# A change to a kernel

A Trainium2 kernel in raw Bass. Each change is traced through the code before it is run; then its result is given, and at the end why.

## The inputs

From the reference program:

~~~python
D_MODEL = 1024
BATCH = 1
SEQ = 512
DEPTH = 2
DEC_BATCH = 8
DEC_SEQ = 16
PAST_LEN = 256
CHUNK = 64
Q_BLOCK = 128
EPS = 1e-6
FOX_HEADS = 6
FOX_DIM = 64
FOX_W = FOX_HEADS * FOX_DIM
DSA_HEADS = 4
DSA_DIM = 64
DSA_W = DSA_HEADS * DSA_DIM
IDX_HEADS = 8
IDX_DIM = 32
TOPK_MAX = 256
MLA_HEADS = 6
MLA_Q_LORA = 256
MLA_KV_LORA = 128
MLA_NOPE = 64
MLA_ROPE = 32
MLA_V = 64
MLA_W = MLA_HEADS * MLA_V
ROPE_THETA = 10000.0
REL_BUCKETS = 32
REL_MAX_DIST = 128
D_FF = -(-8 * D_MODEL // (3 * 256)) * 256
IN_SPLITS = (FOX_W, FOX_W, FOX_W, FOX_HEADS,
             DSA_W, DSA_DIM, DSA_DIM, IDX_HEADS * IDX_DIM, IDX_DIM, IDX_HEADS,
             MLA_Q_LORA, MLA_KV_LORA, MLA_ROPE)
D_IN = sum(IN_SPLITS)
kernel_name = 'hybrid_streaming_encoder_step'
~~~

The reference program's inputs, by name, type and shape:

~~~text
x_prompt: float32 [1, 512, 1024]
x_sample: float32 [8, 16, 1024]
cache_fox_k: float32 [2, 8, 256, 6, 64]
cache_fox_v: float32 [2, 8, 256, 6, 64]
cache_fox_logf: float32 [2, 8, 256, 6]
cache_dsa_k: float32 [2, 8, 256, 64]
cache_dsa_v: float32 [2, 8, 256, 64]
cache_idx_k: float32 [2, 8, 256, 32]
cache_mla_ckv: float32 [2, 8, 256, 128]
cache_mla_kpe: float32 [2, 8, 256, 32]
rel_bias: float32 [32, 4]
norm_mix: float32 [2, 1024]
w_in: float32 [2, 1024, 2254]
fox_gq: float32 [2, 64]
fox_gk: float32 [2, 64]
fox_bf: float32 [2, 6]
dsa_gq: float32 [2, 64]
dsa_gk: float32 [2, 64]
idx_gk: float32 [2, 32]
mla_gqa: float32 [2, 256]
mla_wqb: float32 [2, 256, 576]
mla_gqn: float32 [2, 64]
mla_gqr: float32 [2, 32]
mla_gkv: float32 [2, 128]
mla_gkr: float32 [2, 32]
mla_wkvb: float32 [2, 128, 768]
mla_gkn: float32 [2, 64]
w_fox_out: float32 [2, 384, 1024]
w_dsa_out: float32 [2, 256, 1024]
w_mla_out: float32 [2, 384, 1024]
w_gate: float32 [2, 1024, 3072]
w_o: float32 [2, 1024, 1024]
norm_ffn: float32 [2, 1024]
w_ffn_in: float32 [2, 1024, 5632]
w_ffn_out: float32 [2, 2816, 1024]
~~~

## The kernel

This version passes the check below. Parts that the changes do not touch are left out, as marked.

~~~python
from contextlib import ExitStack
import concourse.bass as bass
from concourse import mybir
F32 = mybir.dt.float32
F32R = mybir.dt.float32r
BF16 = mybir.dt.bfloat16
ALU = mybir.AluOpType
ACT = mybir.ActivationFunctionType
AX = mybir.AxisListType
P = 128
D, DEPTH, SEQ, DECB, DECT, PAST = 1024, 2, 512, 8, 16, 256
FH, DH, MH, IH = 6, 4, 6, 8
HD, IDM, ROPE = 64, 32, 32
QL, KVL = 256, 128
DFF = 2816
TT = (SEQ + DECB * DECT) // P
PT_TILES = SEQ // P
NTOK = TT * P
HALF = NTOK // 2
KD = D // P
MD = HD + ROPE
# ... lines 22 to 24 left out
PAD = -K_SAMPLE % 8
# ... lines 26 to 89 left out
I_FOX, I_MLA, I_DSA = 0, len(FOX_ITEMS), len(FOX_ITEMS) + len(MLA_ITEMS)
ALL_ITEMS = FOX_ITEMS + MLA_ITEMS + DSA_ITEMS
N_ITEMS = len(ALL_ITEMS)
I_FOXS, I_MLAS, I_DSAS = I_MLA - DECB, I_DSA - DECB, N_ITEMS - DECB
# ... lines 94 to 96 left out
SIDE = [[] for _ in range(N_ITEMS + 6)]
# ... lines 98 to 105 left out
for _t in range(TT):
    SIDE[I_FOXS + 2 + _t].append(("mla_turn", _t))
    SIDE[I_FOXS + 1 + _t].append(("mla_norm", _t))
    SIDE[I_FOXS + _t].append(("mla_expand", _t))
    SIDE[I_FOXS - 1 + _t].append(("mla_latent", _t))
for _n in range(len(IX_JOBS)):
    SIDE[_n - _n % 2].append(("index", _n))
    SIDE[_n - _n % 2 + 1].append(("index_sum", _n))
for _n in range(len(PICKS)):
# ... lines 115 to 121 stand in the diff
_JOBS_OF = {"foxs_out": 1, "mlas_out": 1, "dsas_out": 1, "mla_streams": 1, "mla_turn": 4, "mla_absorb": 2, "mla_expand": 4, "mlas_keys": 2, "mla_latent": 1,
            "index": 1}
JOB, JOBS = {}, 0
DSA_ORDER = [TT - 1] + list(range(PT_TILES))
for _part, _jobs in ([(("dsa", _t), 2) for _t in DSA_ORDER] + [(("gate_sums", 0), 2), (("gate_past", 0), 1), (("weights", 0), 1)]
                     + [_part for _b in range(DECB) for _part in
                        [(("fox", _b - 2), 2)] * (0 <= _b - 2 < TT)]
                     + [(_p, 3 if _p == ("mla_expand", TT - 1) else _JOBS_OF[_p[0]]) for _side in SIDE for _p in _side if _p[0] in _JOBS_OF]):
    JOB[_part] = JOBS
# ... lines 131 to 136 left out
for _n, _item in enumerate(ALL_ITEMS):
    _sum += GATE_WEIGHT[_item[0]]
    while (len(GATE_AT) + 1 - GATE_FIRST) * _total <= (GATE_HALVES - GATE_FIRST) * _sum:
        GATE_AT.append(_n - _n % 2 if _n < I_FOXS else _n + 1 - _n % 2 if I_MLA <= _n < I_MLAS - 4
                       else _n + (_n == I_MLAS - 3))
assert len(GATE_AT) == GATE_HALVES
GATE_KEPT = 6
GATES_IN = [[_k for _k in range(GATE_HALVES) if GATE_AT[_k] == _n] for _n in range(N_ITEMS + 6)]
NORMED = [0]
for _item in ALL_ITEMS:
# ... lines 147 to 163 stand in the diff
}
ROOT, ROOT_WIDTHS = {}, []
for _part, _w in ([(("dsa", _t), 6) for _t in range(TT)] + [(("fox", _t), 12) for _t in range(TT)]
                  + [(("latent", _t), 3) for _t in range(TT)]
                  + [(_p, {"mla_expand": 18, "mlas_keys": 12}[_p[0]]) for _side in SIDE for _p in _side
                     if _p[0] in ("mla_expand", "mlas_keys")]):
# ... lines 170 to 173 left out
    def __init__(self, sem, per_layer=0, credit=0):
        self.sem, self.per_layer, self.credit = sem, per_layer, credit
    def at(self, layer, n):
        return layer * self.per_layer + (self.credit + n)
def build_program(nc, io):
    ctx = ExitStack()
    with ctx:
        def sig(name, per_layer=0, credit=0):
            return Signal(ctx.enter_context(nc.semaphore(name)), per_layer, credit)
# ... lines 183 to 201 left out
        def home(name, shape, dt=F32, of=None, off=0):
            at = r_pool + HOME[of or name] + off
            width = 2 if dt == BF16 else 4
            for n in shape[1:]:
                width *= n
            assert at + width <= nc.sbuf_usable_end, name
            return place(name, shape, at, dt)
# ... lines 209 to 234 left out
        xn = home("xn", [P, 2, D])
# ... lines 236 to 240 left out
        relb = home("relb", [P, P])
# ... lines 242 to 256 left out
        p_qk = home("p_qk", [P, TT, 768])
        p_m = home("p_m", [P, TT, 416])
        p_v = home("p_v", [P, TT, 390])
        p_d = home("p_d", [P, TT, 384])
# ... lines 261 to 274 left out
        cumt = home("cumt", [102, SEQ])
# ... lines 276 to 279 left out
        qz = home("qz", [P, 2, FH // 2, 96])
# ... lines 281 to 283 left out
        gate_past = [home(f"gate_past{k}", [120, PAST], BF16) for k in range(2)]
        cum_new = home("cum_new", [102, P])
        gate_new = home("gate_new", [102, P], BF16)
        vc = [home(f"vc{k}", [P, 2, FH * HD], F32, "vc", 3072 * k) for k in range(2)]
        kpe = home("kpe", [P, TT, ROPE])
        ropet = home("ropet", [P, 2, MH, ROPE])
# ... lines 290 to 296 stand in the diff
        av = home("av", [P, 2, P])
# ... lines 298 to 312 stand in the diff
        xt0 = home("xt0", [P, NTOK])
        xt13 = home("xt13", [P, 3, NTOK])
        relu = home("relu", [P, 2, 512])
        pen = home("pen", [P, 1152])
        sdec = home("sdec", [P, PAD + PAST + P])
        iktb = home("iktb", [P, 2, PAST])
        relus = home("relus", [P, 4, PAST + P])
        wz = home("wz", [P, DECB, P])
        zi = home("zi", [P, 2, P])
        expd = home("expd", [P, IH, DECT])
        bias = home("bias", [P, DH, 512])
# ... lines 324 to 338 left out
        ps = ctx.enter_context(nc.psum_tensor("ps", [P, 8, 512], F32))
# ... lines 340 to 366 left out
        it_scores, it_max, it_exp, it_sum, it_tr, it_pt, it_pv, it_out = (
            sig(n, N_ITEMS) for n in ("it_scores", "it_max", "it_exp", "it_sum", "it_tr", "it_pt", "it_pv", "it_out"))
        it_norm = sig("it_norm", NORMED[-1])
        tp_done, tp_out = sig("tp_done", JOBS), sig("tp_out", JOBS)
        dsa_ready, fox_ready, latent_ready = (sig(n, TT) for n in ("dsa_ready", "fox_ready", "latent_ready"))
        heads_ready, lat_ready, wkt_in = sig("heads_ready", TT), sig("lat_ready", DECB), sig("wkt_in", 16)
# ... lines 373 to 379 stand in the diff
        qz_ready, qzm_ready, zd_ready = (sig(n, DECB) for n in ("qz_ready", "qzm_ready", "zd_ready"))
        zi_ready, weights_ready, wz_ready = sig("zi_ready", 1), sig("weights_ready", 1), sig("wz_ready", 1)
        ix_done, ix_relu, ix_dec = (sig(n, DECB) for n in ("ix_done", "ix_relu", "ix_dec"))
# ... lines 383 to 385 left out
        dve_tick, pe_tick, pool_tick, sp_tick = (sig(n) for n in ("dve_tick", "pe_tick", "pool_tick", "sp_tick"))
        def rows_bcast(ap, n):
            return bass.AP(tensor=ap.tensor, offset=ap.offset, ap=[list(ap.ap[0]), [0, n]] + [list(x) for x in ap.ap[1:]])
# ... lines 389 to 403 left out
        SCALE = {"fox": HD ** -0.5, "mla": MD ** -0.5, "dsa": HD ** -0.5}
# ... lines 405 to 428 left out
        block = ctx.enter_context(nc.Block())
        def own_wait(eng, tick):
            eng.sem_inc(tick.sem, 1)
        @block.sync
        def _(sp):
            row = norm_row[:, :]
            strips = bass.AP(tensor=row.tensor, offset=row.offset, ap=[[32 * row.ap[0][0], 4], [1, D // 4]])
            sp.dma_start(strips, io["norms"][0].rearrange("(a n) -> a n", a=4)).then_inc(gnorm_in.sem, 16)
            sp.dma_start(onehot[:, :], io["onehot"]).then_inc(tab_in.sem, 16)
            sp.dma_start(relb[:, :], io["rel_bias"]).then_inc(tab_in.sem, 16)
            sp.dma_start(x_sb[:, 0, :], x_rows[0]).then_inc(x0_in[0].sem, 16)
            sp.dma_start(consts[:, 0:P], io["consts"][:, 0:P]).then_inc(ident_in.sem, 16)
            sp.dma_start(x_sb[:, 1, :], x_rows[1]).then_inc(x0_in[1].sem, 16)
            for L in range(DEPTH):
                def chunk(c, slot, width=1024, layer=L):
                    sp.wait_ge(lo_made.sem, lo_made.at(layer, c - 1))
                    own_wait(sp, sp_tick)
# ... lines 446 to 449 left out
                if L == 0:
# ... lines 451 to 455 left out
                    sp.dma_start(consts[:, P:NCONST], io["consts"][:, P:NCONST]).then_inc(const_in.sem, 16)
                def past(name, b):
# ... lines 458 to 460 left out
                for c in range(4 if L else 2, C_GATE):
                    chunk(c, c % 2, 2 * GROUPS[c // 4][1])
                    if c == 3 and L == 0:
                        load_gains(0)
                        sp.dma_start(masks_f32[:, :], io["masks"]).then_inc(masks_in.sem, 16)
                    if c == 8:
                        sp.wait_ge(w_used.sem, w_used.at(L, 2))
                        own_wait(sp, sp_tick)
                        sp.dma_start(lf_past[:, :, :, :], io["cache_fox_logf"][L]).then_inc(lf_in.sem, 16)
                    if c == 5:
                        sp.dma_start(wkv[:, :, :].rearrange("p h d -> p (h d)"), io["mla_wkvb"][L]).then_inc(wq_in.sem, 16)
                        sp.dma_start(wqb[:, :, :], io["mla_wqb"][L].rearrange("(k p) n -> p k n", p=P)).then_inc(wq_in.sem, 16)
                    if c == 4:
                        if L == 0:
                            sp.wait_ge(tab_early.sem, 1)
                            own_wait(sp, sp_tick)
                            sp.wait_ge(tab_late.sem, 1)
                            own_wait(sp, sp_tick)
                            sp.dma_start(io["bias_rows"].rearrange("h p n -> p h n"), bvec[:, :, :]).then_inc(tab_saved.sem, 16)
                            sp.wait_ge(masks_made.sem, 1)
                            own_wait(sp, sp_tick)
                        sp.wait_ge(y_out.sem, y_out.at(L, 0))
                        own_wait(sp, sp_tick)
                        sp.dma_start(iktb[:, :, :], io["cache_idx_kt"][L]).then_inc(iktb_in.sem, 16)
# ... lines 485 to 487 left out
                own_wait(sp, sp_tick)
                for t in range(TT):
                    sp.dma_start(out_rows("dsa_k", L, t), p_d[:, t, 256:320]).then_inc(store_dsa.sem, 16)
                    sp.dma_start(out_rows("dsa_v", L, t), p_d[:, t, 320:384]).then_inc(store_dsa.sem, 16)
                    sp.dma_start(out_rows("idx_k", L, t), p_i[:, t, 256:288]).then_inc(store_dsa.sem, 16)
                sp.wait_ge(fox_ready.sem, fox_ready.at(L, TT))
                own_wait(sp, sp_tick)
                sp.wait_ge(lf_log.sem, lf_log.at(L, 3))
                own_wait(sp, sp_tick)
# ... lines 497 to 501 left out
                def gate_store(k):
                    m, half = divmod(k, 2)
                    sp.wait_ge(g_moved.sem, g_moved.at(L, k + 1))
                    own_wait(sp, sp_tick)
                    sp.dma_start(io["gates"][m // 3, :, m % 3, half * HALF:(half + 1) * HALF], gst[:, half, :]).then_inc(g_out[half].sem, 16)
# ... lines 507 to 513 left out
                own_wait(sp, sp_tick)
                for t in range(TT):
                    sp.dma_start(out_rows("mla_ckv", L, t), p_m[:, t, QL:QL + KVL]).then_inc(store_mla.sem, 16)
                    sp.dma_start(out_rows("mla_kpe", L, t), kpe[:, t, :]).then_inc(store_mla.sem, 16)
                def fox_keys(b):
# ... lines 519 to 526 stand in the diff
                        at = lambda off, ap: bass.AP(tensor=rows.tensor, offset=h * P * NTOK + off, ap=ap)
                        sp.dma_start(bias[:, h, :], at(P - 1, [[NTOK - 1, P], [1, 512]])).then_inc(bias_in.sem, 16)
                        r = slice(h * DECT, (h + 1) * DECT)
                        sp.dma_start(biasd[r, 0:PAST], at(PAST - 1, [[NTOK - 1, DECT], [1, PAST]])).then_inc(bias_in.sem, 16)
                        sp.dma_start(biasd[r, PAST:PAST + P].rearrange("p (b t) -> p b t", t=DECT),
                                     at(SEQ - 1, [[NTOK - 1, DECT], [0, DECB], [1, DECT]])).then_inc(bias_in.sem, 16)
                def gates_back(n):
                    sp.dma_start(graw[n][:, :, :], io["gates"][n]).then_inc(g_in.sem, 16)
                for step in range(N_ITEMS + 2):
# ... lines 536 to 538 left out
                    if step == 6:
                        sp.wait_ge(store_dsa.sem, store_dsa.at(L, STORED * 3))
                        own_wait(sp, sp_tick)
                        sp.wait_ge(store_fox.sem, store_fox.at(L, STORED * 3))
                        own_wait(sp, sp_tick)
                        sp.wait_ge(store_mla.sem, store_mla.at(L, STORED * 2))
                        own_wait(sp, sp_tick)
                        sp.wait_ge(it_scores.sem, it_scores.at(L, 6))
                        own_wait(sp, sp_tick)
                        for b in range(4):
                            fox_keys(b)
                    if step == 12:
                        sp.wait_ge(it_max.sem, it_max.at(L, 12))
                        own_wait(sp, sp_tick)
                        for b in range(2):
                            sp.dma_start(vc[b][:, :, :], past("fox_v", b)).then_inc(vc_in[b].sem, 16)
                    b = step - (I_FOXS - 2)
                    if 4 <= b < DECB:
                        sp.wait_ge(it_scores.sem, it_scores.at(L, I_FOXS + b - 3))
                        own_wait(sp, sp_tick)
                        fox_keys(b)
                    b = step - (I_FOXS + 2)
                    if 2 <= b < DECB:
                        sp.wait_ge(it_pv.sem, it_pv.at(L, I_FOXS + b - 1))
                        own_wait(sp, sp_tick)
                        sp.dma_start(vc[b % 2][:, :, :], past("fox_v", b)).then_inc(vc_in[b % 2].sem, 16)
                    if step == 40:
                        sp.wait_ge(it_max.sem, it_max.at(L, 39))
# ... lines 567 to 573 stand in the diff
                    if 4 <= b < DECB:
# ... lines 575 to 587 stand in the diff
                        sp.wait_ge(it_max.sem, it_max.at(L, 70))
                        own_wait(sp, sp_tick)
                        sp.wait_ge(it_out.sem, it_out.at(L, 64))
                        own_wait(sp, sp_tick)
                        sp.dma_start(ktbd[0][:, :, :], io["cache_dsa_kt"][L, :, 0:4, :]).then_inc(ktbd_in[0].sem, 16)
                        sp.dma_start(dv_past[:, :, :, :], all_past("dsa_v")).then_inc(dv_in.sem, 16)
                    if step == 73:
                        sp.wait_ge(tp_out.sem, tp_out.at(L, JOB["mla_streams", 0] + 1))
                        own_wait(sp, sp_tick)
                        sp.dma_start(ktbd[1][:, :, :], io["cache_dsa_kt"][L, :, 4:8, :]).then_inc(ktbd_in[1].sem, 16)
                    if step == 73:
                        for half in range(2):
                            sp.wait_ge(g_out[half].sem, g_out[half].at(L, 16 * 3 * GATE_KEPT))
                            own_wait(sp, sp_tick)
                    if step in (73, 75, 77, 78, 79, 80):
                        sp.wait_ge(it_max.sem, it_max.at(L, step - 1))
                        own_wait(sp, sp_tick)
# ... lines 605 to 611 left out
                for n in range(KD - 2):
                    chunk(C_OUTS + 4 + n, n % 2)
                    if n == 1:
                        sp.wait_ge(y_used.sem, y_used.at(L, 9))
                        own_wait(sp, sp_tick)
                        if L:
                            sp.wait_ge(y_out.sem, y_out.at(L, 0))
                            own_wait(sp, sp_tick)
# ... lines 620 to 622 left out
                own_wait(sp, sp_tick)
                sp.dma_start(gnorm[:, :], io["norms"][2 * L + 1].partition_broadcast(P)).then_inc(gnorm_in.sem, 16)
                for c in range(C_O + 2, C_FF):
                    chunk(c, c % 2)
                def ff_chunk(c):
                    before = c - 4 if c >= C_FF + 6 else c - 2
                    if c < C_FF + 4 or c >= C_FF + 6:
                        sp.wait_ge(lo_made.sem, lo_made.at(L, MADE[before]))
                        own_wait(sp, sp_tick)
                    else:
                        sp.wait_ge(ln_tr.sem, ln_tr.at(L, 4 * TT))
                        own_wait(sp, sp_tick)
                    if before - before % 2 in FAST:
                        sp.wait_ge(sums_made.sem, sums_made.at(L, SUMS * (FAST.index(before - before % 2) + 1)))
                        own_wait(sp, sp_tick)
                    sp.dma_start(raw[raw_slot(c)][:, :], io["weights"][L, c]).then_inc(chunk_landed[raw_slot(c)].sem, 16)
# ... lines 639 to 641 left out
                own_wait(sp, sp_tick)
                sp.dma_start(gnorm[:, :], io["norms"][2 * L + 2].partition_broadcast(P)).then_inc(gnorm_in.sem, 16)
# ... lines 644 to 647 left out
                for t in range(TT):
                    if L == DEPTH - 1 and t == TT - 1:
                        sp.wait_ge(x_added.sem, x_added.at(L, 7 * TT))
                        own_wait(sp, sp_tick)
# ... lines 652 to 659 left out
        def _(pe):
# ... lines 661 to 677 left out
            def w_of(c):
                high, low = split_of(c)
                return (high, 0), (high, 1), (low, 0)
            for L in range(DEPTH):
# ... lines 682 to 768 left out
                def bank_of(j):
                    if j >= 2:
                        pe.wait_ge(tp_out.sem, tp_out.at(L, j - 1))
                    return 6 + j % 2
                def moved(j):
                    pe.wait_ge(tp_out.sem, tp_out.at(L, j))
                    own_wait(pe, pe_tick)
                def transposes(j, blocks):
                    bank = bank_of(j)
                    own_wait(pe, pe_tick)
                    for n, src in enumerate(blocks):
                        rows, cols = src.shape[0], src.shape[-1]
                        last = pe.transpose(ps[0:cols, bank, n * P:n * P + rows], src, cst("ident", 0, rows, rows))
                    last.then_inc(tp_done.sem, 1)
                def block(a, n):
                    return bass.AP(tensor=a.tensor, offset=a.offset + n * P, ap=[list(a.ap[0]), [1, P]])
                def pair_scores(i):
# ... lines 786 to 793 left out
                    for e in range(2):
                        r = slice(HD * e, HD * e + HD)
                        mm = pe.matmul(ps[:, (i + e) % 3, 0:width], q[r, t * P:(t + 1) * P], k[r, 0:width], start=True, stop=not masked)
                        if not masked:
                            mm.then_inc(it_scores.sem, 1)
# ... lines 799 to 802 left out
                    if masked:
                        for e in range(2):
                            pe.matmul(ps[:, (i + e) % 3, t * P:width], msk("eye"), msk("causal" if kind == "fox" else "chunk"),
                                      start=False, stop=True).then_inc(it_scores.sem, 1)
                def scores(i):
# ... lines 808 to 812 left out
                    bank, past, new = i % 3, slice(0, PAST), slice(PAST, width)
# ... lines 814 to 822 left out
                    elif kind in ("foxs", "mlas"):
                        s = t % 2
                        if kind == "foxs":
                            if t == 0:
                                pe.wait_ge(gate_past_made.sem, gate_past_made.at(L, 1))
                            pe.wait_ge(ktb_in[t % 4].sem, ktb_in[t % 4].at(L, 16 * (t // 4 + 1)))
                            pe.wait_ge(qz_ready.sem, qz_ready.at(L, t + 1))
# ... lines 830 to 839 stand in the diff
                        for cols, keys in spans:
                            for pair in range(FH // 2):
                                r = slice(32 * pair, 32 * pair + 32)
                                pe.matmul(ps[r, bank, cols], q[:, s, pair, r], keys[:, pair, :], start=cols is past, stop=False)
# ... lines 844 to 861 left out
                    mm.then_inc(it_scores.sem, 1)
# ... lines 863 to 921 left out
                def beside(kind, n):
# ... lines 923 to 946 left out
                    if kind == "mla_turn":
                        pe.wait_ge(heads_ready.sem, heads_ready.at(L, n + 1))
                        if n < PT_TILES:
                            for m, src in enumerate((qa, ka)):
                                transposes(j + 2 * m, [src[:, s, h, :] for h in range(4)])
# ... lines 952 to 961 stand in the diff
                        transposes(j, [av[0:rows, s, :]])
                    if kind == "mla_streams":
                        moved(JOB["mlas_out", DECB - 1] + 1)
                        bank = bank_of(j)
                        for h in range(MH):
                            e, pair = h % 2, h // 2
# ... lines 968 to 970 left out
                    if kind == "mlas_keys":
                        pe.wait_ge(ctb_in[n % 4].sem, ctb_in[n % 4].at(L, 16 * (n // 4 + 1)))
# ... lines 973 to 1019 left out
                pe.matmul(ps[:, bank, 0:DECB], block(expd[:, :, :], 0), cst("bsel"), start=True, stop=True).then_inc(tp_done.sem, 1)
# ... lines 1021 to 1188 left out
        def _(act):
            def copy(dst, src, scale=1.0):
                return act.activation(dst, src, ACT.Copy, scale=scale)
# ... lines 1192 to 1194 left out
            for L in range(DEPTH):
# ... lines 1196 to 1262 left out
                def move(j, make):
                    act.wait_ge(tp_done.sem, tp_done.at(L, j + 1))
                    make(ps[:, 6 + j % 2, :]).then_inc(tp_out.sem, 1)
                def gate_move(k):
# ... lines 1267 to 1271 left out
                    if m >= 3 * GATE_KEPT:
                        dst = graw[m // 3][:, m % 3, half * HALF:(half + 1) * HALF]
                    else:
                        dst = gst[:, half, :]
                        if m:
                            act.wait_ge(g_out[half].sem, g_out[half].at(L, 16 * m))
                    copy(dst, ps[:, 5, 0:HALF]).then_inc(g_moved.sem, 1)
# ... lines 1279 to 1282 left out
                def as_blocks(b, n, rows=P):
                    return b[0:rows, 0:n * P].rearrange("p (k c) -> p k c", k=n)
                def exp(i):
# ... lines 1286 to 1290 left out
                    src = probs if kind[0:3] == "dsa" else ps
# ... lines 1292 to 1307 left out
                def outputs(i):
# ... lines 1309 to 1315 left out
                    else:
                        act.wait_ge(it_sum.sem, it_sum.at(L, i + 1))
                        over = mx[0:rows, i % 6, 3:4]
                        if kind == "dsas":
                            last = copy(av[0:rows, t % 2, :].rearrange("p (r d) -> p r d", r=2), rows_bcast(ps[0:rows, 4, 0:HD], 2), over)
                        else:
# ... lines 1322 to 1327 stand in the diff
                    if kind == "index":
                        w = (IX_JOBS[n][0] + 1) * P
                        if n < 2:
                            act.wait_ge(ix_dec.sem, ix_dec.at(L, DECB))
# ... lines 1332 to 1336 left out
                    if kind == "mla_expand":
# ... lines 1338 to 1349 left out
                        if n < PT_TILES:
                            move(j + 3, lambda b: copy(mv[:, n].rearrange("p h d -> p (h d)"), b[:, 0:384]))
                    if kind == "mla_turn" and n < PT_TILES:
                        move(j, heads_out(qt, 4, MD, n, 0, gcol[0:MD, 2:3]))
                        move(j + 1, heads_out(qt, 2, MD, n, 4, gcol[0:MD, 2:3]))
                        move(j + 2, heads_out(kt, 4, MD, n, 0))
# ... lines 1356 to 1366 stand in the diff
                        for m in range(2):
                            def k_parts(b):
                                copy(lat_scores[:, n % 3, m, :], b[:, 384:384 + MH * DECT])
                                return act.activation((sq_a, sq_b)[m][:, 0:384], b[:, 0:384], ACT.Square)
                            move(j + m, k_parts)
# ... lines 1372 to 1416 left out
                def index_relus(i):
# ... lines 1418 to 1420 left out
                    for j in range(4):
                        act.activation(relus[:, j, :], ps[:, j, 0:PAST + P], ACT.Relu).then_inc(ix_relu.sem, 1)
# ... lines 1423 to 1622 left out
        def _(dve):
# ... lines 1624 to 1632 left out
            for L in range(DEPTH):
                def step(ins):
                    dve.drain()
                    return ins
                def lo(c, slot, width=1024):
                    dve.wait_ge(hi_made.sem, hi_made.at(L, c + 1))
                    high, low = split_of(c)
                    dve.tensor_tensor(low[:, 0:width], raw[raw_slot(c)][:, 0:width], high[:, 0:width].bitcast(F32), ALU.subtract).then_inc(lo_made.sem, 1)
                def norm(q, added):
                    def rest(t):
                        for half in range(2):
                            j = 2 * t + half
                            dve.wait_ge(ln_hi.sem, ln_hi.at(L, 2 * TT * q + j + 1))
                            dst = slice(4 * half, 4 * half + 4), slice(t * P, (t + 1) * P)
# ... lines 1647 to 1712 left out
                def rope(dst, src, n, t):
                    a, b = ropet[:, 0, 0:n, :], ropet[:, 1, 0:n, :]
                    half = ROPE // 2
                    mul(a, src, rows_bcast(cst("cos", ROPE * t, ROPE * t + ROPE), n))
                    mul(b[:, :, 0:half], src[:, :, half:ROPE], rows_bcast(cst("sin", ROPE * t, ROPE * t + half), n))
                    step(mul(b[:, :, half:ROPE], src[:, :, 0:half], rows_bcast(cst("sin", ROPE * t + half, ROPE * t + ROPE), n)))
                    return dve.tensor_tensor(dst, a, b, ALU.add)
# ... lines 1720 to 1768 left out
                dve.scalar_tensor_tensor(gcol[0:HD, 2:3], gcol[0:HD, 2:3], SCALE["mla"], gcol[0:HD, 3:4], ALU.mult, ALU.mult)
                dve.scalar_tensor_tensor(gcol[:, 4:5], gcol[:, 4:5], SCALE["mla"], gcol[:, 3:4], ALU.mult, ALU.mult).then_inc(gcol_made.sem, 1)
# ... lines 1771 to 1794 left out
                for g in range(4):
                    for j in range(4):
                        src = xt13[IDM * g:IDM * g + IDM, 0:2, SEQ + 2 * DECT * j:SEQ + 2 * DECT * j + 2 * DECT]
                        dst = zi[IDM * j:IDM * j + IDM, :, DECT * g:DECT * g + DECT]
# ... lines 1799 to 1831 left out
                def maxima(i):
                    kind, h, t, rows, blocks, width = item_shape(i)
                    s = i % 3
                    src = ps[0:rows, s, 0:width]
                    dve.wait_ge(it_scores.sem, it_scores.at(L, i + 1))
                    if kind[0:3] == "dsa":
# ... lines 1838 to 1840 left out
                        dst = probs[0:rows, s, 0:width]
                        table = bias[:, h, 512 - width:512] if kind == "dsa" else biasd[:, :]
                        step(dve.scalar_tensor_tensor(dst, src, SCALE["dsa"], table, ALU.mult, ALU.add))
                        src = dst
# ... lines 1845 to 1847 left out
                    else:
                        dve.tensor_reduce(mx[0:rows, i % 6, 1:2], src, AX.X, ALU.max, negate=True).then_inc(it_max.sem, 1)
# ... lines 1850 to 1860 left out
                def beside(kind, n):
                    s = n % 2
                    if kind == "index_sum":
# ... lines 1864 to 1866 left out
                        dve.wait_ge(tp_out.sem, tp_out.at(L, JOB["index", n] + 1))
# ... lines 1868 to 1875 left out
                    if kind == "pick":
# ... lines 1877 to 1880 left out
                        if last_round:
                            dst, src = (pen_streams[:, :], sdec[:, PAD:]) if t == "s" else (buf, buf)
                            step(dve.tensor_scalar(dst, src, PICK_AT, NEG, ALU.is_ge, ALU.mult)).then_inc(pen_ready.sem, 1)
                    if kind == "foxs":
                        if n == 0:
                            dve.wait_ge(fills_made.sem, fills_made.at(L, 3))
                        own_queries(qz[:, s, 0, :], qn_fox[:, :, :], n).then_inc(qz_ready.sem, 1)
                    if kind == "mla_expand":
                        dve.wait_ge(tp_out.sem, tp_out.at(L, JOB[kind, n] + 3))
# ... lines 1890 to 1895 left out
                    if kind == "mla_norm":
                        part = ("mla_expand", n)
                        rooted(part)
                        q, q_pe, k = qa[:, s, :, 0:HD], qa[:, s, :, HD:MD], ka[:, s, :, 0:HD]
                        step(mul(q_pe, q_pe, cols_bcast(root_of(part, 6, 12), ROPE)))
                        step(mul(q_pe, q_pe, rows_bcast(gn("gqr"), MH)))
                        if n < PT_TILES:
                            mul(q, q, cols_bcast(root_of(part, 0, 6), HD))
                            mul(k, k, cols_bcast(root_of(part, 12, 18), HD))
                            dve.tensor_copy(ka[:, s, :, HD:MD], rows_bcast(kpe[:, n, :], MH))
                            rope(q_pe, q_pe, MH, n).then_inc(heads_ready.sem, 1)
                        else:
# ... lines 1908 to 1914 stand in the diff
                        part = (kind, n)
# ... lines 1916 to 1921 stand in the diff
                        lat = lat_scores[:, n % 3, :, :].rearrange("p m (h t) -> p (m h) t", t=DECT)
                        mul(lat, lat, cols_bcast(root_of(part, 0, 12), DECT)).then_inc(lat_ready.sem, 1)
                        if n == 0:
# ... lines 1925 to 1931 stand in the diff
                        own_queries(zd[:, s, :], qtd[:, :, :], n).then_inc(zd_ready.sem, 1)
                def at_split(k0, nk, a):
                    dve.wait_ge(w_used.sem, w_used.at(L, C_OUTS))
                    dve.wait_ge(tp_out.sem, tp_out.at(L, JOB["mla_streams", 0] + 1))
                    dve.tensor_copy(h_hi[:, k0:k0 + nk, :], a[:, :, :])
                    dve.drain()
                    at_rest(k0, nk, a)
                def at_rest(k0, nk, a):
                    dve.tensor_tensor(h_lo[:, k0:k0 + nk, :], a[:, :, :], h_hi[:, k0:k0 + nk, :].bitcast(F32), ALU.subtract).then_inc(at_lo.sem, 1)
# ... lines 1941 to 1964 left out
                def mix_rest(n):
                    dve.wait_ge(mix_half.sem, mix_half.at(L, n + 1))
                    dve.tensor_tensor(mix_lo[:, n, :], mixacc[:, n % 2, :], mix_hi[:, n, :].bitcast(F32), ALU.subtract).then_inc(mix_ready.sem, 1)
                for n in range(KD):
# ... lines 1969 to 1972 left out
                    for j, dst in enumerate((acc, term, term)):
# ... lines 1974 to 1977 left out
                        last = mul(halves(dst), halves(graw[n][:, j, :]), two((3 * n + j) % 4)).then_inc(y_used.sem, 1)
                        if j == 0 and n:
                            mix_rest(n - 1)
                        dve.drain()
# ... lines 1982 to 1994 left out
                def t_sum(n, dst, a, b):
                    dve.tensor_tensor(dst, a, b, ALU.subtract).then_inc(t_made.sem, 1)
# ... lines 1997 to 2171 left out
    for w, rows in (("p", (1, SEQ)), ("s", (DECB, DECT)))
    for n, tail in (("fox_k", (FH, HD)), ("fox_v", (FH, HD)), ("fox_logf", (FH,)), ("dsa_k", (HD,)), ("dsa_v", (HD,)),
                    ("idx_k", (IDM,)), ("mla_ckv", (KVL,)), ("mla_kpe", (ROPE,)))]
def kernel(**inputs):
# ... lines 2176 to 2184 left out
        rows = a.reshape(DEPTH, 2, 4, 2, P, FH).transpose(0, 4, 1, 3, 2, 5).reshape(DEPTH, P, 2, 2, 4 * FH)
        for at in (0, 64, 96):
            w[..., at:at + 4 * FH] = rows
        return w
    arrays = {
        "x_prompt": i["x_prompt"], "x_sample": i["x_sample"], "consts": consts, "masks": masks, "onehot": np.tile(onehot, (DH, 1)),
        "rel_bias": np.repeat(i["rel_bias"].T.reshape(DH * 32, 1), P, 1),
        "weights": lay_out_weights(i),
        "gains": np.concatenate([i[n] for n in ("mla_gqa", "mla_gkv", "mla_gkr", "mla_gqr", "fox_gk", "dsa_gk", "idx_gk", "fox_bf")], 1),
        "norms": np.concatenate([np.stack([i["norm_mix"], i["norm_ffn"]], 1).reshape(2 * DEPTH, D), np.zeros((1, D), np.float32)]),
        "mla_wqb": i["mla_wqb"], "mla_wkvb": i["mla_wkvb"],
        "mla_wkvbt": np.ascontiguousarray(i["mla_wkvb"].reshape(DEPTH, KVL, MH // 2, 2, 2 * HD)[..., 0:HD].transpose(0, 3, 4, 2, 1)).reshape(DEPTH, P, MH // 2, KVL),
        "cache_fox_kt": keys_first(flat(i["cache_fox_k"])), "cache_fox_v": flat(i["cache_fox_v"]), "cache_fox_logf": gate_columns(i["cache_fox_logf"]),
# ... lines 2198 to 2204 stand in the diff
    arrays["gcol"] = np.stack([twice("fox_gq"), twice("dsa_gq"), np.concatenate([i["mla_gqn"], pad], 1), twice("mla_gkn"), twice("mla_gqn")], 2)
    nc = bacc.Bacc("TRN2", target_bir_lowering=False, num_devices=1, dynamic_dma_scratch_size=512)
    io = {n: nc.dram_tensor(f"in_{n}", a.shape, F32, kind="ExternalInput").ap() for n, a in arrays.items()}
    for n, shape in OUTPUTS:
        io[n] = nc.dram_tensor(f"out_{n}", shape, F32, kind="ExternalOutput").ap()
    io["bias_rows"] = nc.dram_tensor("bias_rows", (DH, P, NTOK), F32, kind="Internal").ap()
    io["gates"] = nc.dram_tensor("gates", (KD, P, 3, NTOK), F32, kind="Internal").ap()
# ... lines 2212 to 2214 left out
~~~

## The check

Each version is built for the chip and then run in the instruction-level simulator with its race detector on. The run must end, and the outputs must be finite and agree with the reference within bounds. A version can fail by a data race, a semaphore race, a deadlock, NaN or inf, wrong values, a read of memory that it has not written, or a refusal by the build. The simulator fills memory that was never written with NaN and refuses most reads of bytes that still belong to an earlier tile. The race detector takes semaphore waits and drains, with what follows from them, as order. Queue order serves between TensorE's matmuls and transposes, except in the row-tile case below; on another engine it does not order a compute instruction's write after an earlier compute instruction's read, whatever the distance. It also counts as data races, when nothing orders them, two engines on one PSUM bank and 32-partition quadrant, reads included; two matmuls from different row tiles of one tiling mode into one bank and quadrant; and two Pool instructions in which different Q7 cores both read or both write the same 16 partitions, the cores being counted from each operand's start partition. A wait on an engine's compute instruction covers its earlier compute instructions. Most reads of SBUF or PSUM bytes last written under another tensor's name are refused, padding included.

## Change 1, to the kernel above

~~~diff
--- before.py
+++ after.py
@@ -115,7 +115,9 @@
     SIDE[_n].append(("pick", _n))
 SIDE[I_DSA + 6].append(("mla_streams", 0))
 SIDE[I_MLAS - 10].append(("mla_absorb", 0))
-_ORDER = ("index_sum", "foxs_out", "mlas_out", "dsas_out", "mla_streams", "mla_turn", "mla_absorb", "mla_norm", "mlas_norm", "mla_expand", "mlas_keys", "mla_latent",
+for _k in range(2):
+    SIDE[I_MLAS - 13 + _k].append(("mla_rope", _k))
+_ORDER = ("index_sum", "foxs_out", "mlas_out", "dsas_out", "mla_streams", "mla_turn", "mla_rope", "mla_absorb", "mla_norm", "mlas_norm", "mla_expand", "mlas_keys", "mla_latent",
           "foxs", "dsas_keys", "index", "pick")
 for _side in SIDE:
     _side.sort(key=lambda part: _ORDER.index(part[0]))
@@ -147,17 +149,17 @@
     NORMED.append(NORMED[-1] + (_item[0] in ("fox", "mla", "dsa")))
 BRANCHES = ((0, 0, 3), (5, 3, 3), (3, 6, 2))
 HOME = {
-    "mix": 0, "th": 0, "cumt": 0, "rope_past0": 0, "qz": 0, "sdec": 0, "ktbd1": 0, "relb": 0, "olt": 2048,
+    "mix": 0, "th": 0, "cumt": 0, "qz": 0, "sdec": 0, "ktbd1": 0, "relb": 0, "olt": 2048,
     "grow": 2304, "p_m": 3328, "biasd": 5120, "ctb0": 6656, "ktbd0": 6656,
     "wkt": 8704, "lat_scores": 10240, "dv_past": 10752, "zi": 11648, "ka": 11648, "lfr": 12672, "bvec": 12672, "expd": 14720,
     "zd": 14848, "logf": 15232, "qzr": 15360, "at_dsa": 15360, "qf": 16256, "kn_mla": 16256, "qn_mla": 17792,
     "qrope": 19328, "ropet": 22400, "onehot": 22912, "gst": 23936, "bkrep": 26496, "at_fox": 26496, "ikrep": 29056,
     "masks_f32": 25472, "sq_a": 34176, "sq_b": 36480, "v_dsa": 38016, "kpe": 39296, "kt": 39936, "xt13": 39936,
     "gnorm": 40960, "g1": 40960, "ff_act": 45056, "act": 47616, "kf": 47616, "g3": 48640, "rope_new": 52224,
-    "qzm": 52736, "wz": 53760, "ktb0": 53760, "rope_past1": 55040, "ctb1": 57088, "g6": 56320, "p_d": 57856, "mv": 60032, "g7": 64000,
+    "qzm": 52736, "wz": 53760, "ktb0": 53760, "ctb1": 57088, "g6": 56320, "p_d": 57856, "mv": 60032, "g7": 64000,
     "qt": 66176, "relu": 66176, "g4": 71680, "p_i": 71904, "wkv": 78464, "g2": 79360, "wqb": 81536,
     "gate_new": 86144, "cum_new": 86400, "xt0": 87040, "sx": 88576, "qtd": 89600, "probs": 94720, "sg": 100864, "mixacc": 100864,
-    "p_qk": 100864, "bias": 100864, "qa": 100864, "ct": 105472, "xn": 105984, "rx": 105984, "ktb1": 108544,
+    "p_qk": 100864, "bias": 100864, "rope_raw": 100864, "rope_keys0": 81536, "rope_keys1": 142336, "rope_new_raw": 85632, "qa": 100864, "ct": 105472, "xn": 105984, "rx": 105984, "ktb1": 108544,
     "at_mla": 109056, "x_squares": 114176, "ub": 114176, "gate_past1": 116224, "g5": 116736,
     "vc": 116736, "ckvc": 116736, "sums": 118272, "lf_past": 118272, "cum_past": 120192, "qn_fox": 122880, "probs_t": 124928, "iktb": 124928, "relus": 126976, "x_sb": 126464, "gate_past0": 124416, "pen": 133120,
     "av": 137728, "ckv_new": 138752, "g0": 139264, "p_v": 139264, "q_lat": 139264, "kn_fox": 147072,
@@ -290,7 +292,7 @@
         ct = home("ct", [P, 2, 3, P])
         qa = home("qa", [P, 2, MH, MD])
         ka = home("ka", [P, 2, MH, MD])
-        qa_new = home("qa_new", [P, MH * MD], F32, "qa", 2304)
+        qa_new = home("qa_new", [P, MH * HD + 3 * (MH + 1) * ROPE], F32, "qa", 2304)
         ka_new = home("ka_new", [P, MH * HD], F32, "ka", 2304)
         qt, kt = (home(n, [MD, FH, SEQ]) for n in ("qt", "kt"))
         mv = home("mv", [P, PT_TILES, MH, HD])
@@ -298,15 +300,16 @@
         olt = home("olt", [P, MH, P])
         ckv_new = home("ckv_new", [P, KVL])
         qn_mla, kn_mla = (home(n, [P, FH // 2, P]) for n in ("qn_mla", "kn_mla"))
-        qrope = home("qrope", [ROPE, MH, P])
-        rope_new = home("rope_new", [ROPE, P])
-        rope_past = [home(f"rope_past{k}", [ROPE, PAST], F32, f"rope_past{k // 2}", 1024 * (k % 2)) for k in range(4)]
+        qrope = home("qrope", [3 * ROPE, MH, P])
+        rope_new, rope_new_raw = home("rope_new", [3 * ROPE, P], F32R), home("rope_new_raw", [3 * ROPE, P])
+        rope_raw = home("rope_raw", [3 * ROPE, DECB, PAST])
+        rope_keys = [home(f"rope_keys{k}", [3 * ROPE, DECB // 2, PAST], F32R) for k in range(2)]
         ckvc = home("ckvc", [P, DECB, 2, KVL])
         lat_scores = home("lat_scores", [P, 3, 2, MH * DECT])
         wkt, q_lat = home("wkt", [P, MH // 2, KVL]), home("q_lat", [P, MH, P])
         ctb = [home(f"ctb{k}", [P, PAST], F32, f"ctb{k // 2}", 1024 * (k % 2)) for k in range(4)]
         qzm = home("qzm", [P, 2, MH // 2, 96])
-        qzr = home("qzr", [ROPE, 2, 96])
+        qzr = home("qzr", [3 * ROPE, 2, 96], F32R)
         bkrep = home("bkrep", [P, TT, 2, HD])
         ikrep = home("ikrep", [P, TT, 4, IDM])
         qtd = home("qtd", [P, 2, NTOK])
@@ -373,7 +376,8 @@
         lf_abs, lf_log = sig("lf_abs", 1), sig("lf_log", 3)
         lfr_made, grow_made = sig("lfr_made", 1), sig("grow_made", 1)
         vc_in = [sig(f"vc_in{k}", 16 * DECB // 2) for k in range(2)]
-        ktb_in, ctb_in, rope_in = ([sig(f"{n}{k}", 16 * DECB // 4) for k in range(4)] for n in ("ktb_in", "ctb_in", "rope_in"))
+        ktb_in, ctb_in = ([sig(f"{n}{k}", 16 * DECB // 4) for k in range(4)] for n in ("ktb_in", "ctb_in"))
+        rope_in, rope_high, rope_split = sig("rope_in", 16), sig("rope_high", 2), sig("rope_split", 2)
         ckvc_in, cn_made = sig("ckvc_in", 16), sig("cn_made", 1)
         iktb_in, lf_in, gate_past_made = sig("iktb_in", 16), sig("lf_in", 16), sig("gate_past_made", 1)
         dv_in, ktbd_in = sig("dv_in", 16), [sig(f"ktbd_in{k}", 16) for k in range(2)]
@@ -519,8 +523,6 @@
                     sp.dma_start(ktb[b % 4][:, :, :], io["cache_fox_kt"][L, b].rearrange("(r p) n -> p r n", p=P)).then_inc(ktb_in[b % 4].sem, 16)
                 def latents(b):
                     sp.dma_start(ctb[b % 4][:, :], io["cache_mla_ckvt"][L, b]).then_inc(ctb_in[b % 4].sem, 16)
-                def rope_keys(b):
-                    sp.dma_start(rope_past[b % 4][:, :], io["cache_mla_kpet"][L, :, b, :]).then_inc(rope_in[b % 4].sem, 16)
                 def bias_tables():
                     rows = io["bias_rows"]
                     for h in range(DH):
@@ -567,7 +569,7 @@
                         own_wait(sp, sp_tick)
                         for b in range(4):
                             latents(b)
-                            rope_keys(b)
+                        sp.dma_start(rope_raw[:, :, :], io["cache_mla_kpet"][L]).then_inc(rope_in.sem, 16)
                         sp.dma_start(wkt[:, :, :], io["mla_wkvbt"][L]).then_inc(wkt_in.sem, 16)
                         sp.dma_start(ckvc[:, :, :, :], all_past("mla_ckv")).then_inc(ckvc_in.sem, 16)
                     b = step - (I_MLAS - 5)
@@ -575,13 +577,10 @@
                         sp.wait_ge(tp_done.sem, tp_done.at(L, JOB["mlas_keys", b - 4] + 2))
                         own_wait(sp, sp_tick)
                         latents(b)
-                    b = step - (I_MLAS - 2)
-                    if 4 <= b < DECB:
-                        sp.wait_ge(it_scores.sem, it_scores.at(L, I_MLAS + b - 3))
-                        own_wait(sp, sp_tick)
-                        rope_keys(b)
                     if step == 47:
                         sp.wait_ge(it_max.sem, it_max.at(L, 46))
+                        own_wait(sp, sp_tick)
+                        sp.wait_ge(rope_split.sem, rope_split.at(L, 2))
                         own_wait(sp, sp_tick)
                         bias_tables()
                     if step == 71:
@@ -830,10 +829,11 @@
                         else:
                             pe.wait_ge(lat_ready.sem, lat_ready.at(L, t + 1))
                             own_wait(pe, pe_tick)
-                            pe.wait_ge(rope_in[t % 4].sem, rope_in[t % 4].at(L, 16 * (t // 4 + 1)))
+                            if t == 0:
+                                pe.wait_ge(rope_split.sem, rope_split.at(L, 2))
                             pe.wait_ge(qzm_ready.sem, qzm_ready.at(L, t + 1))
                         if kind == "mlas":
-                            pe.matmul(ps[0:rows, bank, past], qzr[:, s, :], rope_past[t % 4][:, :], start=True, stop=False)
+                            pe.matmul(ps[0:rows, bank, past], qzr[:, s, :], rope_keys[t // 4][:, t % 4, :], start=True, stop=False)
                             for m in range(2):
                                 pe.matmul(ps[0:rows, bank, m * P:(m + 1) * P], lat_scores[:, t % 3, m, :], ident, start=False, stop=False)
                         q, spans = (qz, ((past, ktb[t % 4]), (new, kn_fox))) if kind == "foxs" else (qzm, ((new, kn_mla),))
@@ -952,10 +952,10 @@
                                 transposes(j + 2 * m + 1, [src[:, s, h, :] for h in range(4, 6)])
                         else:
                             transposes(j, [block(qa_new[:, :], pair) for pair in range(3)])
-                            rope_cols = [qa_new[:, 384 + ROPE * h:384 + ROPE * h + ROPE] for h in range(MH)]
+                            rope_cols = [qa_new[:, 384 + 3 * ROPE * h:384 + 3 * ROPE * (h + 1)] for h in range(MH)]
                             transposes(j + 1, rope_cols[0:4])
                             transposes(j + 2, rope_cols[4:6])
-                            transposes(j + 3, [block(ka_new[:, :], pair) for pair in range(3)] + [kpe[:, TT - 1, :]])
+                            transposes(j + 3, [block(ka_new[:, :], pair) for pair in range(3)] + [qa_new[:, 960:1056]])
                     if kind in ("foxs_out", "mlas_out", "dsas_out"):
                         i, rows = {"foxs_out": (I_FOXS, 96), "mlas_out": (I_MLAS, 96), "dsas_out": (I_DSAS, DH * DECT)}[kind]
                         pe.wait_ge(it_out.sem, it_out.at(L, i + n + 1))
@@ -1322,6 +1322,9 @@
                             last = copy(av[0:rows, t % 2, :], ps[0:rows, 4, 0:P], over)
                     last.then_inc(it_out.sem, pair_done(i))
                 def beside(kind, n):
+                    if kind == "mla_rope":
+                        act.wait_ge(rope_in.sem, rope_in.at(L, 16))
+                        copy(rope_keys[n][:, :, :], rope_raw[:, 4 * n:4 * n + 4, :]).then_inc(rope_high.sem, 1)
                     if (kind, n) not in JOB:
                         return
                     j, s = JOB[kind, n], n % 2
@@ -1356,11 +1359,12 @@
                         move(j + 3, heads_out(kt, 2, MD, n, 4))
                     if kind == "mla_turn" and n == PT_TILES:
                         move(j, lambda b: copy(qn_mla[:, :, :], as_blocks(b, 3), gcol[:, 4:5]))
-                        move(j + 1, lambda b: copy(qrope[:, 0:4, :], as_blocks(b, 4, ROPE), SCALE["mla"]))
-                        move(j + 2, lambda b: copy(qrope[:, 4:6, :], as_blocks(b, 2, ROPE), SCALE["mla"]))
+                        move(j + 1, lambda b: copy(qrope[:, 0:4, :], as_blocks(b, 4, 3 * ROPE), SCALE["mla"]))
+                        move(j + 2, lambda b: copy(qrope[:, 4:6, :], as_blocks(b, 2, 3 * ROPE), SCALE["mla"]))
                         def new_keys(b):
                             copy(kn_mla[:, :, :], as_blocks(b, 3))
-                            return copy(rope_new[:, :], b[0:ROPE, 384:512])
+                            copy(rope_new_raw[:, :], b[0:3 * ROPE, 384:512])
+                            return copy(rope_new[:, :], b[0:3 * ROPE, 384:512])
                         move(j + 3, new_keys)
                     if kind == "mlas_keys":
                         act.wait_ge(sq_sum.sem, sq_sum.at(L, ROOT[kind, n]))
@@ -1908,7 +1912,11 @@
                             dve.wait_ge(tp_done.sem, tp_done.at(L, JOB["mla_turn", n - 1] + 4))
                             mul(qa_new[:, 0:384].rearrange("p (h d) -> p h d", d=HD), q, cols_bcast(root_of(part, 0, 6), HD))
                             mul(ka_new[:, :].rearrange("p (h d) -> p h d", d=HD), k, cols_bcast(root_of(part, 12, 18), HD))
-                            rope(qa_new[:, 384:576].rearrange("p (h d) -> p h d", d=ROPE), q_pe, MH, n).then_inc(heads_ready.sem, 1)
+                            thrice = qa_new[:, 384:960].rearrange("p (h c d) -> p h c d", c=3, d=ROPE)
+                            dve.tensor_copy(qa_new[:, 960:1056].rearrange("p (c d) -> p c d", c=3), rows_bcast(kpe[:, n, :], 3))
+                            rope(thrice[:, :, 0, :], q_pe, MH, n)
+                            step(dve.tensor_copy(thrice[:, :, 1, :], thrice[:, :, 0, :]))
+                            dve.tensor_copy(thrice[:, :, 2, :], thrice[:, :, 0, :]).then_inc(heads_ready.sem, 1)
                         dve.drain()
                     if kind == "mlas_keys":
                         dve.wait_ge(tp_out.sem, tp_out.at(L, JOB[kind, n] + 2))
@@ -1916,6 +1924,14 @@
                         sums_of(part, 0, sq_a[:, 0:384], HD)
                         step(sums_of(part, 6, sq_b[:, :], HD))
                         roots_of(part, [(0, 12, 1.0 / HD)])
+                    if kind == "mla_rope":
+                        strip = slice(ROPE, 2 * ROPE)
+                        if n == 0:
+                            dve.wait_ge(tp_out.sem, tp_out.at(L, JOB["mla_turn", TT - 1] + 4))
+                            dve.tensor_tensor(rope_new[strip, :], rope_new_raw[strip, :], rope_new[strip, :].bitcast(F32), ALU.subtract)
+                        dve.wait_ge(rope_high.sem, rope_high.at(L, n + 1))
+                        dve.tensor_tensor(rope_keys[n][strip, :, :], rope_raw[strip, 4 * n:4 * n + 4, :], rope_keys[n][strip, :, :].bitcast(F32),
+                                          ALU.subtract).then_inc(rope_split.sem, 1)
                     if kind == "mlas_norm":
                         part = ("mlas_keys", n)
                         rooted(part)
@@ -1925,7 +1941,10 @@
                             dve.wait_ge(fills_made.sem, fills_made.at(L, 4))
                         own_queries(qzm[:, s, 0, :], qn_mla[:, :, :], n)
                         dst = qzr[:, s, :].rearrange("p (h t) -> p h t", h=MH)
-                        dve.tensor_copy(dst, qrope[:, :, DECT * n:DECT * n + DECT]).then_inc(qzm_ready.sem, 1)
+                        src, low = qrope[:, :, DECT * n:DECT * n + DECT], slice(2 * ROPE, 3 * ROPE)
+                        dve.tensor_copy(dst, src)
+                        dve.drain()
+                        dve.tensor_tensor(dst[low], src[low], dst[low].bitcast(F32), ALU.subtract).then_inc(qzm_ready.sem, 1)
                     if kind == "dsas_keys":
                         if n >= 2:
                             dve.wait_ge(it_scores.sem, it_scores.at(L, I_DSAS + n - 1))
@@ -2198,7 +2217,7 @@
         "cache_dsa_kt": np.tile(i["cache_dsa_k"].transpose(0, 3, 1, 2), (1, 2, 1, 1)), "cache_dsa_v": i["cache_dsa_v"],
         "cache_idx_kt": i["cache_idx_k"].reshape(DEPTH, 4, 2, PAST, IDM).transpose(0, 1, 4, 2, 3).reshape(DEPTH, P, 2, PAST),
         "cache_mla_ckv": i["cache_mla_ckv"], "cache_mla_ckvt": keys_first(i["cache_mla_ckv"]),
-        "cache_mla_kpet": np.ascontiguousarray(i["cache_mla_kpe"].transpose(0, 3, 1, 2)),
+        "cache_mla_kpet": np.tile(i["cache_mla_kpe"].transpose(0, 3, 1, 2), (1, 3, 1, 1)),
     }
     twice = lambda n: np.concatenate([i[n], i[n]], 1)
     pad = np.full((DEPTH, HD), MD ** -0.5, np.float32)
~~~

### Trace

1. The diff, in order.
- `SIDE`/`_ORDER`: new part `mla_rope`, k = 0, 1, at `I_MLAS - 13 + k`, sorted after `mla_turn`.
- `HOME`: `rope_past0/1` leave; `rope_raw` 100864, `rope_keys0` 81536, `rope_keys1` 142336 and `rope_new_raw` 85632 enter.
- `qa_new` grows from 576 to 384 + 3·7·32 = 1056 floats. `qrope`, `rope_new` and `qzr` go from 32 to 96 partitions, the last two as F32R. `rope_keys` is two F32R tensors of [96, 4, 256].
- Semaphores: `rope_in` becomes one signal of 16 per layer; `rope_high` and `rope_split` (2 per layer) are new.
- SP: one load of `rope_raw` at step 40 replaces the per-b loads; step 47 also waits for `rope_split` 2.
- PE: the mlas scores wait for `rope_split` 2 at t = 0 and read `rope_keys[t // 4][:, t % 4, :]`; the `mla_turn` transposes of the sample tile take 96 columns.
- ACT: `mla_rope` copies, 96-row moves, and an extra copy to `rope_new_raw`.
- DVE: `mla_norm` for n = 4 writes three copies; new `mla_rope` subtractions; a low strip in `qzr`.
- Host: `cache_mla_kpet` is tiled three times.

2. Bytes of the new homes. `rope_raw` is 8·256·4 = 8192, giving 100864..109056. `rope_keys0` is 4096, giving 81536..85632; `rope_new_raw` is 512, giving 85632..86144, where `gate_new` starts. `rope_keys1` is 142336..146432, below `kn_fox` at 147072. `q_lat` is 3072 bytes from 139264, ending at 142336. `qrope` ends at 19328 + 3072 = 22400, where `ropet` starts. `qa_new` now runs 103168..107392 and enters `ct` (105472..108544). All stay within addresses already in use, so growth of the pool is not a question.

3. Does the wider `qa_new` destroy `ct` while PE still reads it? `ct` is the [P, 2, 3, P] buffer; its reading lines are left out, but expansion of tile 4 is the last part of that chain. `mla_expand` 4 sits at `I_FOXS + 4` and `mla_turn` 3 at `I_FOXS + 5`, so PE issues the expansion first. DVE, before writing `qa_new`, has `dve.wait_ge(tp_done.sem, tp_done.at(L, JOB["mla_turn", n - 1] + 4))` with n = 4. A wait on PE's turn of tile 3 covers the earlier expansion. On the visible schedule this closes.

4. The new DVE sequence in `mla_norm`, n = 4, is followed instruction by instruction:
   - `dve.tensor_copy(qa_new[:, 960:1056]..., rows_bcast(kpe[:, n, :], 3))`: writes columns 960..1055.
   - `rope(thrice[:, :, 0, :], q_pe, MH, n)`: inside are `mul(a, ...)`, `mul(b[:, :, 0:half], ...)`, then `step(mul(b[:, :, half:ROPE], ...))`, which drains, then `return dve.tensor_tensor(dst, a, b, ALU.add)`. The add writes `thrice[:, :, 0, :]` and nothing drains after it.
   - `step(dve.tensor_copy(thrice[:, :, 1, :], thrice[:, :, 0, :]))`: reads `thrice[:, :, 0, :]`.
   - `dve.tensor_copy(thrice[:, :, 2, :], thrice[:, :, 0, :]).then_inc(heads_ready.sem, 1)`.

5. Does `step` put a drain before the first copy? Its body is `dve.drain()` then `return ins`, and `ins` is an argument: the copy is already issued when `step` runs. So the stream is add, copy 1, drain, copy 2. The drain orders copy 2 after the add, but copy 1 follows the add with no drain and no semaphore wait. The bytes for head 0 are 103168 + 1536 = 104704..104831, written by the add and read by copy 1, in all 128 partitions and for all six heads at a stride of 384 bytes. The Trainium skill's VectorE page says a same-engine read after a write is not made safe by the pipeline flush, and reports stale tails measured with no semaphore between. In the old code the rope result went straight to PE through `heads_ready`, so that add needed no drain. This is an unordered read after write, in layer 0 already.

6. Does another line order it? A drain would have to stand between the `return dve.tensor_tensor` and the copy, and both are printed adjacent in effect. The `dve.drain()` that ends `mla_norm` comes later. Nothing closes the suspicion.

7. Transposes and moves. `rope_cols[0]` is 96 columns from 384; four give `ps[0:96, bank, 0:512]`, matching `as_blocks(b, 4, 3 * ROPE)`. The key block lands at 384:512 of 96 rows, matching `b[0:3 * ROPE, 384:512]`. ACT writes `rope_new_raw` over old `wqb` bytes, after `tp_done` of turn 4, which is past the expansion matmuls. This closes.

8. The `rope_raw` load. SP waits `it_max.at(L, 39)`, so maxima of item 38 are done. That needs scores 38, which PE issues after the foxs items that read `ktb[2]` (108544..111616) and after turn 4, provided the item numbering is 24 + 8 for fox; the item lists are left out. The overlay with `bias` at 100864 is guarded by step 47's wait on `rope_split` 2: the second DVE subtraction waits `rope_high` 2, so both readers are finished. The load needs nothing from step 47, so no cycle is seen.

9. `mla_rope` on DVE. ACT copies [96, 4, 256] and increments `rope_high`; DVE waits n + 1 and subtracts on partitions 32..63, with both inputs and the output in one quadrant. `rope_new` is touched after `tp_out` at `JOB["mla_turn", TT - 1] + 4`, the fourth move, which also covers the raw copy. PE waits for 2, so every half is ready. This closes.

10. `qzr`. The copy fills 96 rows, `dve.drain()` follows, then partitions 64..95 become `src - hi`, and that instruction signals `qzm_ready`. Here the drain is in the right place. The products are hi·hi, k-low·q-hi and k-high·q-low, the intended three terms. The host tile gives (DEPTH, 96, 8, 256), equal to the shape of `rope_raw`. Both matmul operands are F32R.

11. Weighing. Memory overlays, counts and arithmetic hold as far as printed. The one certain fault is step 5: `thrice[:, :, 0, :]` is read by the first copy directly after the add that writes it, with only queue order between. It stands on every schedule, and the detector counts only waits and drains there. The forecast is a data race on `qa_new`, on DVE.

Verdict before the run: it fails with a data race (chance of passing: 4 in 100).

### Result

The version failed with a data race.

~~~text
RaceCondition: Single-core race (core 0)
READ(qa_new_164) without proper synchronization with prior op WRITE(qa_new_164) which is DVE instruction #513, but this READ is only synchronized with DVE instructions through #512.
Prior Instruction I-23069 : DVE TensorTensor out=[dt.float32@qa_new_164_set+384:[[1056, 128], [96, 6], [1, 32]]] in=[dt.float32@ropet_160_set:[[384, 128], [1, 192]], dt.float32@ropet_160_set+192:[[384, 128], [1, 192]]] op=AluOpType.add 
Current Instruction I-23070 : DVE TensorCopy out=[dt.float32@qa_new_164_set+416:[[1056, 128], [96, 6], [1, 32]]] in=[dt.float32@qa_new_164_set+384:[[1056, 128], [96, 6], [1, 32]]] 
~~~

## Trying a fix

Step 5 of the trace found this. The prior instruction, DVE #513, is the add ending `rope`, which writes `qa_new` from element 384; the read at I-23070 is the copy to 416, ordered only through #512. A drain must separate them.

~~~diff
--- before.py
+++ after.py
@@ -1915,5 +1915,5 @@
                             thrice = qa_new[:, 384:960].rearrange("p (h c d) -> p h c d", c=3, d=ROPE)
                             dve.tensor_copy(qa_new[:, 960:1056].rearrange("p (c d) -> p c d", c=3), rows_bcast(kpe[:, n, :], 3))
-                            rope(thrice[:, :, 0, :], q_pe, MH, n)
+                            step(rope(thrice[:, :, 0, :], q_pe, MH, n))
                             step(dve.tensor_copy(thrice[:, :, 1, :], thrice[:, :, 0, :]))
                             dve.tensor_copy(thrice[:, :, 2, :], thrice[:, :, 0, :]).then_inc(heads_ready.sem, 1)
~~~

`step` drains after the add is issued, so both copies follow a finished `thrice[:, :, 0, :]`. No semaphore count or address changes, and `heads_ready` still comes from the last copy. Another new DVE read after a DVE write, in `qzr`, already has its drain. The remaining risk is a fault that the first race hid: the new homes lie over buffers whose last readers are partly in left-out lines, and the layer 1 reload of `wqb` must follow `rope_keys0`. Chance of passing: 75 in 100.

The patched version passed the check.

The run confirms that the unordered read behind the add was the only fault that this check finds, though the patched version was not run on a chip. The patch cures it and gives up no part of the change. A semaphore wait on the add would have ordered the copies too, so a drain was not the only cure. Whether `qzr` holds the only other new DVE read after a DVE write rests on left-out lines, since the writer of `kpe`, which `mla_norm` now also copies for tile 4, is not printed. The `step` kept around the first copy now drains between two copies that only share a source, so that drain is no longer needed here. The forecast's doubts over left-out lines are met in the simulator only.

## Why change 1 failed

The deciding rule is that queue order alone does not order a DVE read after a DVE write. It comes from the check's description of its detector and from the message, and the VectorE page of the Trainium skill agrees.

A chip may be exposed too: the skill page reports stale reads measured on trn2 between consecutive DVE ops with no semaphore, for a `[P, 1]` scalar operand and for a copy of a tile's tail. Whether any element would be stale in this copy, which reads the whole strip from its start, was not run.

The trace in hindsight. The forecast was right, by the right cause. Steps 4 and 5 decided it, and they hold. Step 3 rested partly on left-out readers of `ct`, and step 8 on left-out item lists and the unprinted shape of `ktb`. The patched version settles, for the simulator only, the doubts on overlays, waits and operand legality, since it adds nothing but one drain behind the add. The trace named no second fault.

To carry over. When a change adds a same-engine reader of an instruction's result, as here of a helper's last instruction that used to signal only another engine, check that a drain, or a wait that covers the writer, falls between them. A wrapper such as `step(ins)` drains after the instruction it wraps, so it does not order that instruction's own reads.
